# A change to a kernel

A Trainium2 kernel in Tile. Each change is traced through the code before it is run; then its result is given, and at the end why.

## The inputs

From the reference program:

~~~python
D_MODEL = 1024
BATCH = 1
SEQ = 512
DEPTH = 1
PLE_DIM = 256
MIX_W = 512
N_BRANCH = 4
POOL_WINDOWS = (2, 4, 8, 16)
POOL_GROUP = MIX_W // len(POOL_WINDOWS)
RWKV_HEAD = 64
RWKV_HEADS = MIX_W // RWKV_HEAD
RWKV_DECAY_RANK = 64
RWKV_A_RANK = 64
RWKV_G_RANK = 128
RWKV_LN_EPS = 64e-5
RWKV_IN = 3 * MIX_W + RWKV_DECAY_RANK + RWKV_A_RANK + RWKV_G_RANK
RWKV_SPLITS = [MIX_W, 2 * MIX_W, 3 * MIX_W, 3 * MIX_W + RWKV_DECAY_RANK,
               3 * MIX_W + RWKV_DECAY_RANK + RWKV_A_RANK]
SG_CHUNK = 128
SG_GROUPS = 4
SG_GROUP_W = MIX_W // SG_GROUPS
SG_LN_EPS = 1e-5
HGRN_EXPAND = 128
HGRN_HEADS = MIX_W // HGRN_EXPAND
HGRN_CHUNK = 64
GATE_FLOOR = 1e-30
D_FF = 2816
CONV_W = 3
NORM_EPS = 1e-6
COL_A = MIX_W
COL_B = RWKV_IN
COL_C = 2 * MIX_W
COL_D = 3 * MIX_W
COL_G = N_BRANCH * D_MODEL
D_IN = COL_A + COL_B + COL_C + COL_D + COL_G
IN_SPLITS = [COL_A, COL_A + COL_B, COL_A + COL_B + COL_C, COL_A + COL_B + COL_C + COL_D]
_first_inputs = setup_inputs
~~~

## The kernel

This version passes the check below. Parts that the changes do not touch are left out, as marked.

~~~python
import math
from contextlib import ExitStack, nullcontext
import concourse.bass as bass
import concourse.tile as tile
from concourse import mybir
from concourse.masks import make_identity
from concourse._compat import with_exitstack
F32 = mybir.dt.float32
F32R = mybir.dt.float32r
I32 = mybir.dt.int32
AF = mybir.ActivationFunctionType
ALU = mybir.AluOpType
AX = mybir.AxisListType
P = 128
T = 512
NT = T // P
D = 1024
KD = D // P
W = 512
KW = W // P
DFF = 2816
KF = DFF // P
PLE = 256
C = 64
NCH = T // C
WB = 256
# ... lines 27 to 32 stand in the diff
                  sg_b, hgrn_lb, hgrn_norm, w_branch, w_out, norm_ffn, ffn_up, ffn_conv, ffn_conv_b, ffn_down,
                  norm_ple, ple_proj, ple_gate, norm_final, out, dbg=None):
    nc = tc.nc
    V, S, G, PE = nc.vector, nc.scalar, nc.gpsimd, nc.tensor
    x2, p2, out2 = x[0], p[0, 0], out[0]
    w_in, pool_w, sg_w, w_branch, w_out = w_in[0], pool_w[0], sg_w[0], w_branch[0], w_out[0]
    ffn_up, ffn_down, ple_proj, ple_gate = ffn_up[0], ffn_down[0], ple_proj[0], ple_gate[0]
    cp = ctx.enter_context(tc.tile_pool(name="cp", bufs=1))
    wp = ctx.enter_context(tc.tile_pool(name="wp", bufs=1))
    hp = ctx.enter_context(tc.tile_pool(name="hp", bufs=1))
    sp = ctx.enter_context(tc.tile_pool(name="sp", bufs=2))
    pm = ctx.enter_context(tc.tile_pool(name="pm", bufs=3, space=bass.MemoryType.PSUM))
    ps = ctx.enter_context(tc.tile_pool(name="ps", bufs=5, space=bass.MemoryType.PSUM))
    dp = ctx.enter_context(tc.tile_pool(name="dp", bufs=2, space=bass.MemoryType.DRAM))
    def mm_ps(name):
        return pm.tile([P, T], F32, tag="mm", name=name)
    def sm_ps(name):
        return ps.tile([P, T], F32, tag="sm", name=name)
    def split(src, hi, lo, lo_eng=V):
        S.copy(hi, src)
        lo_eng.tensor_tensor(lo, src, hi.bitcast(F32), ALU.subtract)
# ... lines 54 to 56 left out
    def urgent(n=4000):
        return tc.high_priority(offset=n)
    def wload(src, a, b, name, early=True):
        g = max(1, 1024 // b)
        res = []
        with (tc.high_priority() if early else nullcontext()):
            for k0 in range(0, a, g):
                kn = min(g, a - k0)
                raw, hi, lo = (wp.tile([P, 1024], dt, tag=tg, name=f"{tg}_{name}{k0}", bufs=nb)
                               for tg, dt, nb in (("wr", F32, NWR), ("wh", F32R, NWS), ("wl", F32R, NWS)))
                raw, hi, lo = (t[:, :kn * b].rearrange("p (a b) -> p a b", a=kn) for t in (raw, hi, lo))
                nc.sync.dma_start(raw, src[:, k0:k0 + kn, :])
                split(raw, hi, lo)
                res += [(hi[:, k, :], lo[:, k, :]) for k in range(kn)]
        return res
    def wcols(w, c0, name, early=True):
        return wload(w[:, c0:c0 + WB].rearrange("(k p) c -> p k c", p=P), KD, WB, name, early)
    def mm3(o, l, r, first, last):
        PE.matmul(o, l[0], r[0], start=first, stop=False)
        PE.matmul(o, l[0], r[1], start=False, stop=False)
        PE.matmul(o, l[1], r[0], start=False, stop=last)
    def gemm(o, w, col, m, first=True, last=True):
        n = len(w)
        for k in range(n):
            mm3(o, [t[:, col:col + P] for t in w[k]], m[k], first and k == 0, last and k == n - 1)
    def gemm_tok(o, w, m, t):
        n = len(w)
        for k in range(n):
            mm3(o, [h[:, t * P:(t + 1) * P] for h in m[k]], w[k], k == 0, k == n - 1)
# ... lines 86 to 92 left out
    ctab = {}
    def load_cols(vecs, name, q=nc.sync):
        rows = sum(n for _, n, _ in vecs)
        st = sp.tile([P, P], F32, tag="vst", name=f"vst_{name}")
        r = 0
        for ap, n, _ in vecs:
            q.dma_start(st[r:r + n, :], ap.rearrange("(n p) -> n p", p=P))
            r += n
        pt = sm_ps(f"pvc_{name}")
        PE.transpose(pt[:, :rows], st[:rows, :], ident[:rows, :rows])
        ct = cp.tile([P, rows], F32, name=f"cols_{name}")
        V.tensor_copy(ct, pt[:, :rows])
        r = 0
        for _, n, key in vecs:
            ctab[key] = ct[:, r:r + n]
            r += n
    phA = ExitStack()
    rg = phA.enter_context(tc.tile_pool(name="rg", bufs=1))
    def rt(name, dt=F32):
        return rg.tile([P, T], dt, tag="r", name=name, bufs=NR)
# ... lines 113 to 119 stand in the diff
    for t in range(NT):
        for i in range(2):
            nc.sync.dma_start(xh[t][i], x2[t * P:(t + 1) * P, i * T:(i + 1) * T])
    load_cols([(norm_mix[0], 8, "nmix")], "a")
    hTt, hT = htile("hT")
    ss = sp.tile([P, 2, NT], F32, tag="st", name="xss")
    for t in range(NT):
# ... lines 127 to 131 left out
    S.activation(rr, rr, AF.Sqrt, scale=1.0 / D, bias=epst[:, 0:1])
# ... lines 133 to 147 left out
    R = rt("Rh")
# ... lines 149 to 164 left out
    m01 = cp.tile([P, 2], F32, name="m01")
    G.memset(m01, 0.0)
    G.memset(m01[0:64, 0:1], 1.0)
    G.memset(m01[64:128, 1:2], 1.0)
    blk64 = cp.tile([P, 2, C], F32, name="blk64")
    V.tensor_copy(blk64, m01.unsqueeze(2).broadcast_to([P, 2, C]))
    blkf = blk64.rearrange("p a b -> p (a b)")
    sid = cp.tile([P, C], F32, name="sid")
    V.tensor_tensor(sid, ident[:, 0:C], ident[:, C:P], ALU.add)
    upr = cp.tile([P, P], F32, name="upr")
# ... lines 175 to 182 stand in the diff
    V.tensor_tensor(slt, sle, sid, ALU.subtract)
    zer = cp.tile([P, C], F32, name="zer")
    G.memset(zer, 0.0)
    omu = cp.tile([P, 14], F32, name="omu")
    V.tensor_scalar(omu, ctab["mu"], -1.0, 1.0, ALU.mult, ALU.add)
    oka = cp.tile([P, 4], F32, name="oka")
    V.tensor_scalar(oka, ctab["ka"], -1.0, 1.0, ALU.mult, ALU.add)
    lbs = cp.tile([P, 6, 4], F32, name="lbs")
# ... lines 191 to 194 left out
    V.tensor_tensor(lbs[:, 3], lbs[:, 2], lbs[:, 2], ALU.subtract)
    V.tensor_scalar(lbs[:, 4], lbs[:, 3], -1.0, 1.0, ALU.mult, ALU.add)
    V.tensor_scalar(lbs[:, 5], lbs[:, 4], -1.0, None, ALU.mult)
    low, oml, noml = lbs[:, 3], lbs[:, 4], lbs[:, 5]
    merged = hp.tile([P, KD, T], F32, tag="mg", name="merged")
    bo = {}
    def branch_out(k, i, src):
# ... lines 202 to 208 stand in the diff
        pt = mm_ps(f"px{name}")
        gemm(pt, w, col, hT)
        m = rt(f"xb{name}")
        S.activation(m, pt, AF.Identity, scale=omu[:, ct:ct + 1])
        V.scalar_tensor_tensor(m[:, 1:], pt[:, :T - 1], ctab["mu"][:, ct:ct + 1], m[:, 1:], ALU.mult, ALU.add)
        return m
    lora = rg.tile([P, W], F32, tag="lora", name="lora")
    nc.sync.dma_start(lora[0:64, :], rwkv_w2[0])
    nc.sync.dma_start(lora[64:128, :], rwkv_a2[0])
    g2t = rg.tile([P, W], F32, tag="g2t", name="g2t")
# ... lines 219 to 224 stand in the diff
        S.activation(m12[0:64, :], t12[0:64, :], AF.Tanh)
# ... lines 226 to 246 stand in the diff
        E3 = ch3(E)
        pa = sm_ps(f"pa{j}")
        PE.matmul(pa, lora[64:128, j * P:(j + 1) * P], m12[64:128, :], start=True, stop=True)
        a = rt(f"a{j}")
        S.activation(a, pa, AF.Sigmoid, bias=ctab["a0"][:, js])
        kk = rt(f"kk{j}")
        S.activation(kk, k, AF.Square, scale=ctab["kk"][:, js])
        pk = sm_ps(f"pk{j}")
        PE.matmul(pk, blkf, kk, start=True, stop=True)
# ... lines 256 to 261 left out
        kp = rt(f"kp{j}")
        V.tensor_scalar(kp, a, ctab["ka"][:, js], oka[:, js], ALU.mult, ALU.add)
        V.tensor_tensor(kp, kp, k, ALU.mult)
        ard = [rg.tile([P, HC, 3 * C], F32, tag="ard", name=f"ard{j}_{i}", bufs=NA) for i in range(2)]
        for i in range(2):
            o, cs = ard[i], slice(i * HC, (i + 1) * HC)
            V.scalar_tensor_tensor(o[:, :, 1:C], kk3[:, cs, 1:], -1.0, E3[:, cs, :C - 1], ALU.mult, ALU.mult)
            V.tensor_scalar(o[:, :, 0:1], kk3[:, cs, 0:1], -1.0, None, ALU.mult)
            V.tensor_tensor(o[:, :, C:2 * C], ch3(r)[:, cs], E3[:, cs], ALU.mult)
            G.tensor_tensor(o[:, :, 2 * C:], bc(sid.unsqueeze(1), HC, C), bc(E3[:, cs, C - 1:C], HC, C), ALU.mult)
# ... lines 272 to 279 stand in the diff
        G.tensor_tensor(rkp, kp, r, ALU.mult)
        pb = sm_ps(f"pb{j}")
# ... lines 282 to 322 stand in the diff
            tv = tmp[:, :s * n].rearrange("p (a b) -> p a b", a=s)
            V.tensor_tensor(tv, U[:, 0:s, s:s + 1].broadcast_to([32, s, n]),
                            U[:, s:s + 1, s + 1:].broadcast_to([32, s, n]), ALU.mult)
            V.tensor_tensor(U[:, 0:s, s + 1:], U[:, 0:s, s + 1:], tv, ALU.add)
        Uf = U.rearrange("p a b -> p (a b)")
# ... lines 328 to 395 stand in the diff
            V.bn_stats(st6[:, c, :], Ys3[:, c, :])
            V.bn_aggr(mv[:, c, :], st6[:, c, :])
        rs = rg.tile([P, NCH], F32, tag="rs", name=f"rs_{j}")
        S.activation(rs, mv[:, :, 1], AF.Sqrt, bias=epst[:, 1:2])
        V.reciprocal(rs, rs)
        V.tensor_tensor(Ys3, Ys3, bc(mv[:, :, 0:1], NCH, C), ALU.subtract)
        V.tensor_tensor(Ys3, Ys3, bc(rs.unsqueeze(2), NCH, C), ALU.mult)
        pyt = sm_ps(f"pyt{j}")
        for c in range(NCH):
            for h in range(2):
                PE.matmul(pyt[hr(h), c * C:(c + 1) * C], Ys3[hr(h), c, :], sid[hr(h)], start=True, stop=True)
        yo = Ys
        S.activation(yo, pyt, AF.Identity, scale=ctab["lnw"][:, js], bias=ctab["lnb"][:, js])
        G.tensor_tensor(yo, yo, bv, ALU.add)
        pgt = sm_ps(f"pgt{j}")
# ... lines 411 to 464 stand in the diff
        V.tensor_scalar(z[:, :n], z[:, :n], 0.044715, 1.0, ALU.mult, ALU.add)
# ... lines 466 to 473 stand in the diff
        for g in range(4):
            PE.transpose(pwt[:, g * P:(g + 1) * P], wst[:, g, :], ident)
        wT = ft("sgwT")
        wT4 = wT.rearrange("p (a b) -> p a b", a=4)
        V.tensor_tensor(wT4, pwt.rearrange("p (a b) -> p a b", a=4), bc(upr.unsqueeze(1), 4, P), ALU.mult)
        l2 = ft("sgl2")[0:2, :]
        r2 = ft("sgr2")[0:2, :]
        G.memset(l2, 1.0)
        nc.scalar.dma_start(l2[0:1, :], sg_ln_b[0:1])
        nc.scalar.dma_start(r2[1:2, :], sg_b.rearrange("l g t -> l (g t)"))
        prs = sm_ps("sgrs")
        PE.matmul(prs[0:1, :], ones[:, 0:1], wT, start=True, stop=True)
        V.tensor_copy(r2[0:1, :], prs[0:1, :])
        pbb = sm_ps("sgbb")
        for g in range(4):
            PE.matmul(pbb[:, g * P:(g + 1) * P], l2[:, g * P:(g + 1) * P], r2[:, g * P:(g + 1) * P],
# ... lines 490 to 502 stand in the diff
        for t in range(NT):
            V.bn_stats(s6[:, t, :], vs[t])
            V.bn_aggr(mv[:, t, :], s6[:, t, :])
        S.activation(rs, mv[:, :, 1], AF.Sqrt, bias=epst[:, 2:3])
# ... lines 507 to 533 stand in the diff
            mf = c64(f"lmt{l}")
            mfv = mf.rearrange("p (b r) -> p b r", b=nb)
            G.affine_select(out=mfv, in_=ones[:, :C].rearrange("p (b r) -> p b r", b=nb),
                            pattern=[[-2 * m, nb], [0, m]], compare_op=ALU.is_ge, fill=0.0, base=0,
                            channel_multiplier=1)
            G.affine_select(out=mfv, in_=mfv, pattern=[[2 * m, nb], [0, m]], compare_op=ALU.is_ge, fill=0.0,
                            base=m - 1, channel_multiplier=-1)
            mi = rg.tile([P, C], I32, tag=f"lm{l}", name=f"lm{l}")
# ... lines 542 to 553 stand in the diff
            h = hb * 2 + hh
            pq = mm_ps(f"phq{h}")
            gemm(pq, wq, hh * P, hT)
            q = hq[h] = rt(f"hq{h}")
            S.activation(q, pq, AF.Sigmoid)
            V.tensor_tensor(q, q, pq, ALU.mult)
        wf = wcols(w_in, hc0 + W + hb * WB, f"hgf{hb}")
        for hh in range(2):
            h = hb * 2 + hh
            hs = slice(h, h + 1)
            pf = mm_ps(f"phf{h}")
            gemm(pf, wf, hh * P, hT)
            Kt = hk[h] = rt(f"hk{h}")
            S.activation(Kt, pf, AF.Sigmoid)
            g = hg[h] = rt(f"hg{h}")
            V.tensor_scalar(g, Kt, oml[:, hs], low[:, hs], ALU.mult, ALU.add)
            V.tensor_scalar(g, g, 1e-30, None, ALU.max)
            V.tensor_scalar(Kt, Kt, noml[:, hs], oml[:, hs], ALU.mult, ALU.add)
    def hgrn_head(h):
        r4 = lambda q: q.rearrange("p (t s) -> p t s", t=NT)
        hs = slice(h, h + 1)
        q, Kt, g = hq[h], hk[h], hg[h]
        pd = sm_ps(f"phd{h}")
        for t in range(NT):
            PE.matmul(pd[:, t * P:(t + 1) * P], Kt[:, t * P:(t + 1) * P], q[:, t * P:(t + 1) * P],
                      start=True, stop=True)
        AT = rt(f"hA{h}")
# ... lines 581 to 587 stand in the diff
            pl = sm_ps(f"phl{h}_{l}")[:, :NT * C]
            for t in range(NT):
                qv = Qt[:, t * P:(t + 1) * P].rearrange("p (b w r) -> p b w r", w=2, r=m)[:, :, 1, :]
                PE.matmul(pl[:, t * C:(t + 1) * C].rearrange("p (b r) -> p b r", r=m),
                          Kt[:, t * P:(t + 1) * P], qv, start=True, stop=True)
            av = AT.rearrange("p (t b w r) -> p t b w r", t=NT, w=2, r=m)[:, :, :, 1, :]
            V.copy_predicated(av, bc(lm[l].rearrange("p (b r) -> p b r", r=m).unsqueeze(1), NT, nb, m),
                              pl.rearrange("p (t b r) -> p t b r", t=NT, r=m))
            Qv = Qt.rearrange("p (b w r) -> p b w r", w=2, r=m)[:, :, 1, :]
# ... lines 597 to 603 stand in the diff
            g = gn
        A1, A2 = rt(f"hA1_{h}"), rt(f"hA2_{h}")
        p1 = sm_ps(f"ph1_{h}")
        for b in range(2):
# ... lines 608 to 614 stand in the diff
            PE.matmul(p2_[:, b * 2 * P:(b + 1) * 2 * P], Kt[:, b * P:(b + 1) * P], Qt[:, 2 * P:],
                      start=True, stop=True)
        S.copy(A2, p2_)
        po = sm_ps(f"pho{h}")
        for t in range(NT):
            terms = [(AT3[:, t, :], t)]
            if t % 2:
                terms.append((A1[:, (t // 2) * P:(t // 2 + 1) * P], t - 1))
# ... lines 623 to 629 left out
        on = rt(f"hon{h}")
        S.activation(on, po, AF.Square)
        rs = rg.tile([P, NT], F32, tag="hrs", name=f"hrs{h}", bufs=2)
        V.tensor_reduce(rs, r4(on), AX.X, ALU.add)
        S.activation(rs, rs, AF.Sqrt, scale=1.0 / P, bias=epst[:, 0:1])
        V.reciprocal(rs, rs)
        V.tensor_tensor(r4(on), r4(po), bc(rs.unsqueeze(2), NT, P), ALU.mult)
        pT = sm_ps(f"phT{h}")
        for t in range(NT):
            PE.transpose(pT[:, t * P:(t + 1) * P], on[:, t * P:(t + 1) * P], ident)
# ... lines 640 to 704 stand in the diff
        return rb.tile([P, T], dt, tag="b", name=name, bufs=NB)
    mT = [(rt(f"mTh{m}", F32R), rt(f"mTl{m}", F32R)) for m in range(KD)]
    for m in range(KD):
        split(merged[:, m, :], *mT[m], G)
    def sums(acc, name):
        pt = sm_ps(f"ps_{name}")
# ... lines 711 to 723 left out
    def scaled(dst, src, m, key, name, ring, lo_eng=G):
# ... lines 725 to 733 left out
    _, x1n = htile("x1n")
    for mb in range(4):
# ... lines 736 to 749 left out
    def split2(src, name):
        hi, lo = at(f"{name}h"), at(f"{name}l")
# ... lines 752 to 754 left out
    R = bt("R")
    S.copy(R, pR)
    def conv(pt, ct, name):
        u, c = bt(f"u{name}"), bt(f"c{name}")
        V.tensor_tensor(u, pt, R, ALU.mult)
        cs = slice(ct, ct + 1)
        S.activation(c, u, AF.Identity, scale=ctab["cw2"][:, cs], bias=ctab["cb"][:, cs])
# ... lines 762 to 785 left out
    pT = []
# ... lines 787 to 795 left out
    _, x2n = htile("x2n")
    acc2 = bt("acc2")
    for mb in range(4):
# ... lines 799 to 813 left out
    for t in range(NT):
        for n in range(2):
            po = mm_ps(f"ppp{t}_{n}")
# ... lines 817 to 819 left out
    for t in range(NT):
        for n in range(2):
            px = sm_ps(f"px2{t}_{n}")
# ... lines 823 to 831 left out
    def ple(nb, t):
        cs = slice((nb % 2) * WB, (nb % 2 + 1) * WB)
        po = mm_ps(f"ppg{nb}_{t}")[:, :WB]
        gemm_tok(po, wpg[nb], x2n, t)
        sg = bt(f"sg{nb}_{t}")[:, :WB]
        S.activation(sg, po, AF.Sigmoid, scale=r2[:, t:t + 1])
# ... lines 838 to 865 left out
def kernel(**inputs):
# ... lines 867 to 872 left out
    arrays, args = {}, []
    for name in _INS:
        a = _np.ascontiguousarray(inputs[name])
        arrays[f"in_{name}_dram"] = a
        args.append(nc.dram_tensor(f"in_{name}_dram", a.shape, _mybir.dt.from_np(a.dtype), kind="ExternalInput").ap())
    for i, (shape, dtype) in enumerate(_OUTS):
        dt = _mybir.dt.from_np(_np.dtype(dtype))
        args.append(nc.dram_tensor(f"out_{i}_dram", shape, dt, kind="ExternalOutput").ap())
# ... lines 881 to 885 left out
~~~

## The check

Each version is built for the chip and then run in the instruction-level simulator with its race detector on. The run must end, and the outputs must be finite and agree with the reference within bounds. A version can fail by a data race, a semaphore race, a deadlock, NaN or inf, wrong values, a read of memory that it has not written, or a refusal by the build. The simulator fills memory that was never written with NaN and refuses most reads of bytes that still belong to an earlier tile. Tile gives a tile its slot at its first write; tiles of one tag take their slots in the order in which the code first writes them, while other ready work may be reordered; a deadlock over slots is found when the kernel is built.

## Change 1, to the kernel above

~~~diff
--- before.py
+++ after.py
@@ -27,6 +27,13 @@
 NR, NF, NB, NWR, NWS, NBO, NA = 20, 8, 9, 3, 4, 8, 4
 NORM_EPS = 1e-6
 GELU_C = 2.0 * math.sqrt(2.0 / math.pi)
+ORDER = """
+lora w.0 x.0.1 x.0.0 x.0.2 prep.0 forms.0 pool.0 pool.1 cols inv.0 !w.1 !x.1.1 !x.1.0 !x.1.2 !prep.1 merge.0.0 merge.0.1 !chain.0 !fin.0 !forms.1 inv.1 !w.2 !x.2.1 !x.2.0 !x.2.2 !prep.2 merge.0.2 merge.0.3
+!chain.1 !fin.1 !forms.2 inv.2 sgp sgv.0 sgv.1 sgn sgu.0 sgu.1 !w.3 !x.3.1 !x.3.0 !x.3.2 !prep.3 !chain.2 !fin.2 !forms.3 inv.3 merge.2.0 merge.2.1 merge.2.2
+masks hv.0 hv.1 !chain.3 !fin.3 hg.0 merge.2.3 out !head.0 !head.1 merge.1.0 merge.1.1 hg.1 !head.2 !head.3
+merge.1.2 merge.1.3 gate.3.0 gate.3.1 gate.3.2 gate.3.3 merge.3.0 merge.3.1 merge.3.2 merge.3.3
+"""
+PHASE_B = True
 @with_exitstack
 def hybrid_kernel(ctx, tc, x, p, norm_mix, w_in, pool_w, pool_scale, rwkv_mu, rwkv_w0, rwkv_w2, rwkv_a0,
                   rwkv_a2, rwkv_g2, rwkv_kk, rwkv_ka, rwkv_rk, rwkv_ln_w, rwkv_ln_b, sg_ln_w, sg_ln_b, sg_w,
@@ -113,7 +120,7 @@
     def ft(name):
         return rg.tile([P, T], F32, tag="f", name=name, bufs=NF)
     def c64(name):
-        return rg.tile([P, C], F32, tag="c64", name=name, bufs=6)
+        return rg.tile([P, C], F32, tag="c64", name=name, bufs=2)
     xq = [rg.tile([P, T], F32, tag="bo", name=f"xq{t}", bufs=NBO) for t in range(NBO)]
     hf = [ft(f"hf{k}") for k in range(KD)]
     xh = [[rt(f"x{t}_{i}") for i in range(2)] for t in range(NT)]
@@ -175,8 +182,8 @@
     G.memset(upr, 1.0)
     G.affine_select(out=upr, in_=upr, pattern=[[1, P]], compare_op=ALU.is_ge, fill=0.0, base=0,
                     channel_multiplier=-1)
-    slt = cp.tile([P, C], F32, name="slt")
-    sle = cp.tile([P, C], F32, name="sle")
+    msk = cp.tile([P, 2 * C], F32, name="msk")
+    slt, sle = msk[:, 0:C], msk[:, C:]
     um = cp.tile([P, P], F32, name="um")
     V.tensor_tensor(um, upr, blkf, ALU.mult)
     V.tensor_tensor(sle, um[:, 0:C], um[:, C:P], ALU.add)
@@ -202,7 +209,7 @@
         hi = rg.tile([P, T], F32R, tag="bo", name=f"boh{k}_{i}", bufs=NBO)
         lo = rg.tile([P, T], F32R, tag="bo", name=f"bol{k}_{i}", bufs=NBO)
         split(src, hi, lo, G)
-        bo.setdefault(k, []).append((hi, lo))
+        bo.setdefault(k, [None] * 4)[i] = (hi, lo)
     def bc(ap, *shape):
         return ap.broadcast_to([P, *shape])
     def xb_tile(w, col, ct, name):
@@ -219,6 +226,7 @@
     nc.sync.dma_start(g2t, rwkv_g2[0])
     m12 = rg.tile([P, T], F32, tag="m12", name="m12")
     lgs = rg.tile([P, T], F32, tag="lgs", name="lgs")
+    ready = set()
     def rwkv_lora():
         wl = wcols(w_in, W + 3 * W, "lora", early=False)
         t12 = xb_tile(wl, 0, 12, "12")
@@ -226,21 +234,30 @@
         S.copy(m12[64:128, :], t12[64:128, :])
         t13 = xb_tile(wl, P, 13, "13")
         S.activation(lgs, t13, AF.Sigmoid)
+        ready.add("lora")
     def ch3(t):
         return t.rearrange("p (c s) -> p c s", c=NCH)
     def hr(h):
         return slice(h * C, (h + 1) * C)
     HC = NCH // 2
-    def bdiag(src, name):
-        o = [rt(f"{name}_{i}") for i in range(2)]
-        for i in range(2):
-            G.tensor_tensor(o[i].rearrange("p (c h s) -> p c h s", c=HC, h=2),
-                            bc(src[:, i * HC:(i + 1) * HC, :].unsqueeze(2), HC, 2, C),
-                            bc(m01.unsqueeze(1).unsqueeze(3), HC, 2, C), ALU.mult)
-        return lambda c: o[c // HC][:, (c % HC) * P:(c % HC + 1) * P]
-    rw = {}
-    def rwkv_prep(j, r, k, v, wd):
+    rw = [{} for _ in range(4)]
+    def c4(t):
+        return t.rearrange("p (c h x) -> p c h x", c=HC, h=2)
+    def rwkv_decay(j):
+        assert "lora" in ready
+        pt = sm_ps(f"pw{j}")
+        PE.matmul(pt, lora[0:64, j * P:(j + 1) * P], m12[0:64, :], start=True, stop=True)
+        wd = rt(f"wd{j}")
+        S.activation(wd, pt, AF.Sigmoid, bias=ctab["w0"][:, j:j + 1])
+        S.activation(wd, wd, AF.Exp, scale=-math.exp(-0.5))
+        rw[j]["wd"] = wd
+    def rwkv_proj(j, q):
+        c = W + q * W + j * P
+        w = wload(w_in[:, c:c + P].rearrange("(k p) c -> p k c", p=P), KD, P, f"rkv{q}_{j}", early=j > 0)
+        rw[j][q] = xb_tile(w, 0, q * 4 + j, f"{q}_{j}")
+    def rwkv_prep(j):
         js = slice(j, j + 1)
+        r, k, v, wd = (rw[j].pop(n) for n in (0, 1, 2, "wd"))
         E = rt(f"E{j}")
         for c in range(NCH):
             V.tensor_tensor_scan(E[:, c * C:(c + 1) * C], wd[:, c * C:(c + 1) * C], zer, 1.0, ALU.mult, ALU.add)
@@ -272,8 +289,6 @@
         Em = nr
         V.reciprocal(Em, E)
         V.tensor_tensor(a, kk, a, ALU.mult)
-        V.tensor_tensor(a, a, Em, ALU.mult)
-        bdB = bdiag(ch3(a), f"bdB{j}")
         rkb = rg.tile([P, P], F32, tag="rkb", name=f"rkb{j}")
         V.tensor_scalar(rkb, blkf, ctab["rk"][:, js], None, ALU.mult)
         rkp = kk
@@ -282,41 +297,55 @@
         PE.matmul(pb, rkb, rkp, start=True, stop=True)
         bv = rt(f"bv{j}")
         V.tensor_tensor(bv, pb, v, ALU.mult)
-        V.tensor_tensor(kp, kp, Em, ALU.mult)
-        bdK = bdiag(ch3(kp), f"bdK{j}")
-        pv = sm_ps(f"pv{j}")
+        BK = [c4(rt(f"BK{j}_{i}")) for i in range(2)]
+        for i in range(2):
+            cs = slice(i * HC, (i + 1) * HC)
+            V.tensor_tensor(BK[i][:, :, 0, :], ch3(a)[:, cs], ch3(Em)[:, cs], ALU.mult)
+            V.tensor_tensor(BK[i][:, :, 1, :], ch3(kp)[:, cs], ch3(Em)[:, cs], ALU.mult)
+        dec = rg.tile([C, NCH, 2], F32, tag="dec", name=f"dec{j}", bufs=2)
+        G.tensor_copy(dec[:, :, 0], E3[0:C, :, C - 1])
+        pe = sm_ps(f"pe{j}")[0:C, 0:NCH]
+        PE.matmul(pe, sid[C:P, :], E3[C:P, :, C - 1], start=True, stop=True, tile_position=(C, 0))
+        S.copy(dec[:, :, 1], pe)
+        M = [c4(rt(f"M{j}_{i}")) for i in range(2)]
+        for i in range(2):
+            pv = c4(sm_ps(f"pv{j}_{i}"))
+            for c in range(HC):
+                t0 = (i * HC + c) * C
+                for h in range(2):
+                    PE.matmul(pv[C:P, c, h, :], v[hr(h), t0:t0 + C], sid[hr(h)], start=True, stop=True,
+                              tile_position=(h * C, C))
+            S.copy(M[i][C:P], pv[C:P])
+        TA = [rt(f"TA{j}_{i}") for i in range(2)]
+        for i in range(2):
+            pm_ = sm_ps(f"pm{j}_{i}")
+            PE.matmul(pm_[0:C].rearrange("p (c x) -> p c x", c=HC), sid[C:P, :], ard[i][C:P, :, 0:2 * C],
+                      start=True, stop=True, tile_position=(C, 0))
+            S.copy(TA[i][0:C], pm_[0:C])
+        rw[j].update(ard=ard, bv=bv, BK=BK, dec=dec, M=M, TA=TA)
+    def rwkv_forms(j):
+        ard, BK = rw[j]["ard"], rw[j]["BK"]
+        AR = [rt(f"AR{j}_{i}").rearrange("p (c h x) -> p c h x", c=2, h=2) for i in range(4)]
+        BKe = [c4(rt(f"BKe{j}_{i}")) for i in range(2)]
+        scr1 = dp.tile([C, 2 * T], F32, tag="scr1", name=f"scr1_{j}")
+        s1 = scr1.rearrange("s (c h t) -> s c h t", c=NCH, h=2)
         for c in range(NCH):
+            i, ci = c // HC, c % HC
+            pg = sm_ps(f"pg{j}_{c}")[:, :6 * C].rearrange("p (h x) -> p h x", h=2)
             for h in range(2):
-                PE.matmul(pv[hr(h), c * C:(c + 1) * C], v[hr(h), c * C:(c + 1) * C], sid[hr(h)],
+                PE.matmul(pg[:, h, :], BK[i][hr(h), ci].rearrange("p q s -> p (q s)"), ard[i][hr(h), ci, :],
                           start=True, stop=True)
-        Vt = rt(f"Vt{j}")
-        S.copy(Vt, pv)
-        def forms(bd, names, masks):
-            f = [ch3(rt(f"{n}{j}")) for n in names]
-            for c0 in range(0, NCH, 2):
-                pg = sm_ps(f"pg{names[0]}{j}_{c0}")[:, :6 * C].rearrange("p (c x) -> p c x", c=2)
-                for i in range(2):
-                    PE.matmul(pg[:, i, :], bd(c0 + i), ard[c0 // HC][:, c0 % HC + i, :], start=True, stop=True)
-                for q in range(3):
-                    o, src = f[q][:, c0:c0 + 2], pg[:, :, q * C:(q + 1) * C]
-                    if masks[q] is None:
-                        S.copy(o, src)
-                    else:
-                        V.tensor_tensor(o, src, bc(masks[q].unsqueeze(1), 2, C), ALU.mult)
-            return f
-        Lr, Prb, Bb = forms(bdB, ("Lr", "Prb", "Bb"), (slt, sle, None))
-        scr1 = dp.tile([P, T], F32, tag="scr1", name=f"scr1_{j}")
-        nc.scalar.dma_start(scr1, Lr.rearrange("p c s -> p (c s)"))
+            V.tensor_tensor(AR[c // 2][:, c % 2], pg[:, :, 0:2 * C], bc(msk.unsqueeze(1), 2, 2 * C), ALU.mult)
+            S.copy(BKe[i][:, ci], pg[:, :, 2 * C:])
+            if c % 2:
+                nc.scalar.dma_start(s1[:, c - 1:c + 1], AR[c // 2][0:C, :, :, 0:C])
         U = rg.tile([32, 32, 32], F32, tag="U", name=f"U{j}")
-        s1 = scr1.rearrange("(h f s) (c g t) -> h f c s g t", h=2, f=2, c=NCH, g=2)
-        for h in range(2):
-            for f in range(2):
-                q = (nc.scalar, nc.sync)[f]
-                q.dma_start(U[(h * 2 + f) * 8:(h * 2 + f) * 8 + 8], s1[h, f, :, :, f, :])
-        Mak, Prk, Kb = forms(bdK, ("Mak", "Prk", "Kb"), (slt, sle, None))
-        rw[j] = dict(E3=E3, ard=ard, bv=bv, Vt=Vt, Lr=Lr, Prb=Prb, Bb=Bb, Mak=Mak, Prk=Prk, Kb=Kb, U=U)
+        sf = scr1.rearrange("(f s) (c g t) -> f c s g t", f=2, g=2, t=32)
+        for f in range(2):
+            (nc.scalar, nc.sync)[f].dma_start(U[f * 16:(f + 1) * 16], sf[f, :, :, f, :])
+        rw[j].update(AR=AR, BKe=BKe, U=U)
     def rwkv_inverse(j):
-        U, Lr = rw[j]["U"], rw[j]["Lr"]
+        U, AR, ard, TA = (rw[j][n] for n in ("U", "AR", "ard", "TA"))
         tmp = rg.tile([32, 16 * 16], F32, tag="Ut", name=f"Ut{j}")
         for s in range(1, 31):
             n = 31 - s
@@ -328,68 +357,80 @@
         V.memset(Uf[:, 0:1024:33], 1.0)
         scr2 = dp.tile([32, 1024], F32, tag="scr2", name=f"scr2_{j}")
         nc.scalar.dma_start(scr2, Uf)
-        TT = ch3(rt(f"TT{j}"))
-        s2 = scr2.rearrange("(b c) (s t) -> b s c t", c=NCH, s=32)
-        for b_ in range(4):
-            h0 = (b_ % 2) * 32
-            if h0:
-                G.memset(TT[b_ * 32:(b_ + 1) * 32, :, 0:32], 0.0)
-            (nc.scalar, nc.sync)[b_ % 2].dma_start(TT[b_ * 32:(b_ + 1) * 32, :, h0:h0 + 32], s2[b_])
-        Ts = rg.tile([P, NCH, 32], F32, tag="Ts", name=f"Ts{j}")
-        V.transpose(Ts, TT[:, :, 0:32])
-        Ws = rg.tile([P, NCH, 32], F32, tag="Ws", name=f"Ws{j}")
-        pw = sm_ps(f"pW{j}")[:, :NCH * 32].rearrange("p (c x) -> p c x", c=NCH)
-        pt = sm_ps(f"pT{j}")[:, :NCH * 32].rearrange("p (c x) -> p c x", c=NCH)
-        for h in range(2):
-            f0, f1 = slice(h * C, h * C + 32), slice(h * C + 32, h * C + 64)
-            for c in range(NCH):
-                PE.matmul(pw[f1, c, :], Lr[f0, c, 32:], Ts[f0, c, :], start=True, stop=True,
-                          tile_position=(h * C, h * C + 32))
-            V.tensor_copy(Ws[f1], pw[f1])
-            for c in range(NCH):
-                PE.matmul(pt[f0, c, :], Ws[f1, c, :], TT[f1, c, 32:], start=True, stop=True,
-                          tile_position=(h * C + 32, h * C))
-            V.tensor_copy(TT[f0, :, 32:], pt[f0])
+        s2 = scr2.rearrange("(f i c) (s t) -> f i s c t", f=2, i=2, s=32)
+        TT = [t[C:P].rearrange("p (c x) -> p c x", c=2 * HC) for t in TA]
+        lo, hi = slice(0, 32), slice(32, 64)
+        Ts = Ws = rg.tile([P, 2, 2 * HC, 32], F32, tag="Ts", name=f"Ts{j}")
+        for i in range(2):
+            G.memset(TT[i][hi, :, 0:32], 0.0)
+            for f in range(2):
+                (nc.scalar, nc.sync)[f].dma_start(TT[i][f * 32:f * 32 + 32, :, f * 32:f * 32 + 32], s2[f, i])
+        pw = sm_ps(f"pW{j}").rearrange("p (i c x) -> p i c x", i=2, c=2 * HC)
+        pt = sm_ps(f"pT{j}").rearrange("p (i c x) -> p i c x", i=2, c=2 * HC)
+        for i in range(2):
+            V.transpose(Ts[0:32, i], TT[i][lo, :, 0:32])
+            for c in range(2 * HC):
+                q = i * HC + c // 2
+                PE.matmul(pw[96:P, i, c, :], AR[q // 2][0:32, q % 2, c % 2, 32:C], Ts[0:32, i, c, :],
+                          start=True, stop=True, tile_position=(0, 96))
+        V.tensor_copy(Ws[96:P], pw[96:P])
+        for i in range(2):
+            for c in range(2 * HC):
+                PE.matmul(pt[C:96, i, c, :], Ws[96:P, i, c, :], TT[i][hi, c, 32:],
+                          start=True, stop=True, tile_position=(96, C))
+            V.tensor_copy(TT[i][lo, :, 32:], pt[C:96, i])
+        for q in range(4):
+            cs = slice(q % 2 * 2, q % 2 * 2 + 2)
+            G.tensor_copy(AR[q][0:C, :, 0, 0:C], ard[q // 2][0:C, cs, 0:C])
+            G.tensor_copy(AR[q][0:C, :, 1, 0:C], ch4(TA[q // 2])[0:C, cs, 0:C])
         rw[j]["TT"] = TT
+    def ch4(t):
+        return t.rearrange("p (c x) -> p c x", c=HC)
     def rwkv_chain(j):
+        ard, AR, BKe, M, TA, TT, dec = (rw[j][n] for n in ("ard", "AR", "BKe", "M", "TA", "TT", "dec"))
+        Ys = rg.tile([P, T], F32, tag="y", name=f"Ys{j}", bufs=1)
+        Ys3 = ch3(Ys)
+        for c in range(NCH):
+            i, ci = c // HC, c % HC
+            m, ar = M[i][:, ci], AR[c // 2][:, c % 2]
+            ks = slice(0 if c else C, P)
+            two = lambda t: t.rearrange("p (h x) -> p h x", h=2)
+            px = two(sm_ps(f"cx{j}_{c}")[:, :P])
+            py = sm_ps(f"cy{j}_{c}")[:, :C]
+            X = two(rg.tile([P, P], F32, tag="cX", name=f"X{j}_{c}", bufs=2))
+            for h in range(2):
+                PE.matmul(px[C:P, h, :], ar[ks, h, 0:C], m[ks, h, :], start=True, stop=True,
+                          tile_position=(ks.start, C))
+            V.tensor_copy(X[C:P], px[C:P])
+            if c:
+                for h, R in enumerate((ard[i][0:C, ci, C:2 * C], ch4(TA[i])[0:C, ci, C:])):
+                    PE.matmul(py[hr(h)], R, m[0:C, h, :], start=True, stop=False, tile_position=(0, h * C))
+                DS = two(rg.tile([C, P], F32, tag="cD", name=f"D{j}_{c}", bufs=2))
+                G.tensor_tensor(DS, m[0:C], dec[:, c, :].unsqueeze(2).broadcast_to([C, 2, C]), ALU.mult)
+            pu = two(sm_ps(f"cu{j}_{c}")[:, :P])
+            for h in range(2):
+                PE.matmul(pu[0:C, h, :], TT[i][:, 2 * ci + h, :], X[C:P, h, :], start=True, stop=True,
+                          tile_position=(C, 0))
+            V.tensor_copy(m[0:C], pu[0:C])
+            if c < NCH - 1:
+                pst = two(sm_ps(f"cs{j}_{c}")[:, :P])
+                for h in range(2):
+                    PE.matmul(pst[0:C, h, :], BKe[i][:, ci, h, :], m[:, h, :], start=True, stop=True,
+                              tile_position=(0, 0))
+                nx = M[(c + 1) // HC][0:C, (c + 1) % HC]
+                if c:
+                    V.tensor_tensor(nx, DS, pst[0:C], ALU.add)
+                else:
+                    V.tensor_copy(nx, pst[0:C])
+            for h in range(2):
+                PE.matmul(py[hr(h)], ar[:, h, C:], m[:, h, :], start=c == 0, stop=True,
+                          tile_position=(0, h * C))
+            S.copy(Ys3[:, c, :], py)
+        rw[j]["Ys"] = Ys
+    def rwkv_finish(j):
         js = slice(j, j + 1)
-        E3, ard, bv, Vt, Prb, Bb, Mak, Prk, Kb, TT = (rw[j][n] for n in (
-            "E3", "ard", "bv", "Vt", "Prb", "Bb", "Mak", "Prk", "Kb", "TT"))
-        Ys = rg.tile([P, T], F32, tag="y", name=f"Ys{j}", bufs=1)
-        Ys3, Vt3 = ch3(Ys), ch3(Vt)
-        St = Sn = None
-        for c in range(NCH):
-            A, R = (ard[c // HC][:, c % HC, q * C:(q + 1) * C] for q in range(2))
-            px = sm_ps(f"cx{j}_{c}")[:, :C]
-            for h in range(2):
-                PE.matmul(px[hr(h)], Mak[hr(h), c, :], Vt3[hr(h), c, :], start=True, stop=St is None)
-                if St is not None:
-                    PE.matmul(px[hr(h)], A[hr(h)], St[hr(h)], start=False, stop=True)
-            X = c64(f"X{j}_{c}")
-            V.tensor_copy(X, px)
-            pu = sm_ps(f"cu{j}_{c}")[:, :C]
-            for h in range(2):
-                PE.matmul(pu[hr(h)], TT[hr(h), c, :], X[hr(h)], start=True, stop=True)
-            Uc = c64(f"Uc{j}_{c}")
-            V.tensor_copy(Uc, pu)
-            if c < NCH - 1:
-                pst = sm_ps(f"cs{j}_{c}")[:, :C]
-                for h in range(2):
-                    PE.matmul(pst[hr(h)], Kb[hr(h), c, :], Vt3[hr(h), c, :], start=True, stop=False)
-                    PE.matmul(pst[hr(h)], Bb[hr(h), c, :], Uc[hr(h)], start=False, stop=True)
-                Sn = c64(f"S{j}_{c}")
-                if St is None:
-                    V.tensor_copy(Sn, pst)
-                else:
-                    V.scalar_tensor_tensor(Sn, St, E3[:, c, C - 1:C], pst, ALU.mult, ALU.add)
-            py = sm_ps(f"cy{j}_{c}")[:, :C]
-            for h in range(2):
-                PE.matmul(py[hr(h)], Prk[hr(h), c, :], Vt3[hr(h), c, :], start=True, stop=False)
-                if St is not None:
-                    PE.matmul(py[hr(h)], R[hr(h)], St[hr(h)], start=False, stop=False)
-                PE.matmul(py[hr(h)], Prb[hr(h), c, :], Uc[hr(h)], start=False, stop=True)
-            S.copy(Ys3[:, c, :], py)
-            St = Sn
+        Ys, bv = rw[j]["Ys"], rw[j]["bv"]
+        Ys3 = ch3(Ys)
         st6 = rg.tile([P, NCH, 6], F32, tag="st6", name=f"st6_{j}")
         mv = rg.tile([P, NCH, 2], F32, tag="mv", name=f"mv_{j}")
         for c in range(NCH):
@@ -411,54 +452,46 @@
         PE.matmul(pgt, g2t[:, j * P:(j + 1) * P], lgs, start=True, stop=True)
         V.tensor_tensor(yo, yo, pgt, ALU.mult)
         nc.scalar.dma_start(scr3[j * P:(j + 1) * P, :], yo)
+        rw[j]["done"] = True
     scr3 = dp.tile([W, T], F32, tag="scr3", name="scr3", bufs=1)
     def rwkv_out():
+        assert all(r["done"] for r in rw)
         for j in range(4):
             y = ft(f"ry{j}")
             nc.scalar.dma_start(y, scr3[j * P:(j + 1) * P, :])
             branch_out(1, j, y)
-    def rwkv_start(j):
-        pt = sm_ps(f"pw{j}")
-        PE.matmul(pt, lora[0:64, j * P:(j + 1) * P], m12[0:64, :], start=True, stop=True)
-        wd = rt(f"wd{j}")
-        S.activation(wd, pt, AF.Sigmoid, bias=ctab["w0"][:, j:j + 1])
-        S.activation(wd, wd, AF.Exp, scale=-math.exp(-0.5))
-        rkv = {}
-        for q in (1, 0, 2):
-            c = W + q * W + j * P
-            w = wload(w_in[:, c:c + P].rearrange("(k p) c -> p k c", p=P), KD, P, f"rkv{q}_{j}", early=j > 0)
-            rkv[q] = xb_tile(w, 0, q * 4 + j, f"{q}_{j}")
-        rwkv_prep(j, rkv[0], rkv[1], rkv[2], wd)
-    def pool_branch():
-        pw = ft("poolw").rearrange("p (a b) -> p a b", a=4)
-        nc.scalar.dma_start(pw, pool_w.rearrange("g c d -> c g d"))
-        inv = rg.tile([P, 16], F32, tag="inv", name="inv")
-        for i in range(16):
-            G.memset(inv[:, i:i + 1], 1.0 / (i + 1))
-        for gb in range(2):
-            w = wcols(w_in, gb * WB, f"pool{gb}")
-            for gg in range(2):
-                g = gb * 2 + gg
-                win = 2 << g
-                pt = mm_ps(f"ppl{g}")
-                gemm(pt, w, gg * P, hT)
-                a = ft(f"pla{g}")
-                S.copy(a, pt)
-                cur, d = a, 1
-                while d < win:
-                    nx = ft(f"pls{g}_{d}")
-                    G.tensor_copy(nx[:, :d], cur[:, :d])
-                    G.tensor_tensor(nx[:, d:], cur[:, d:], cur[:, :T - d], ALU.add)
-                    cur, d = nx, 2 * d
-                m = ft(f"plm{g}")
-                V.tensor_tensor(m[:, :win], cur[:, :win], inv[:, :win], ALU.mult)
-                V.tensor_scalar(m[:, win:], cur[:, win:], 1.0 / win, None, ALU.mult)
-                V.tensor_tensor(m, m, a, ALU.subtract)
-                po = sm_ps(f"plo{g}")
-                PE.matmul(po, pw[:, g, :], m, start=True, stop=True)
-                y = ft(f"ply{g}")
-                S.activation(y, po, AF.Copy, scale=ctab["psc"][:, g:g + 1])
-                branch_out(0, g, y)
+    pl = {}
+    def pool_group(gb):
+        if not pl:
+            pl["w"] = rg.tile([P, T], F32, tag="bo", name="poolw", bufs=NBO).rearrange("p (a b) -> p a b", a=4)
+            nc.scalar.dma_start(pl["w"], pool_w.rearrange("g c d -> c g d"))
+            pl["inv"] = rg.tile([P, 16], F32, tag="inv", name="inv")
+            for i in range(16):
+                G.memset(pl["inv"][:, i:i + 1], 1.0 / (i + 1))
+        pw, inv = pl["w"], pl["inv"]
+        w = wcols(w_in, gb * WB, f"pool{gb}")
+        for gg in range(2):
+            g = gb * 2 + gg
+            win = 2 << g
+            pt = mm_ps(f"ppl{g}")
+            gemm(pt, w, gg * P, hT)
+            a = ft(f"pla{g}")
+            S.copy(a, pt)
+            cur, d = a, 1
+            while d < win:
+                nx = ft(f"pls{g}_{d}")
+                G.tensor_copy(nx[:, :d], cur[:, :d])
+                G.tensor_tensor(nx[:, d:], cur[:, d:], cur[:, :T - d], ALU.add)
+                cur, d = nx, 2 * d
+            m = ft(f"plm{g}")
+            V.tensor_tensor(m[:, :win], cur[:, :win], inv[:, :win], ALU.mult)
+            V.tensor_scalar(m[:, win:], cur[:, win:], 1.0 / win, None, ALU.mult)
+            V.tensor_tensor(m, m, a, ALU.subtract)
+            po = sm_ps(f"plo{g}")
+            PE.matmul(po, pw[:, g, :], m, start=True, stop=True)
+            y = ft(f"ply{g}")
+            S.activation(y, po, AF.Copy, scale=ctab["psc"][:, g:g + 1])
+            branch_out(0, g, y)
     def gelu_to(dst, pt, n, name):
         z = ft(f"gz{name}")
         S.activation(z[:, :n], pt, AF.Square)
@@ -466,8 +499,9 @@
         V.tensor_tensor(z[:, :n], z[:, :n], pt, ALU.mult)
         S.activation(z[:, :n], z[:, :n], AF.Sigmoid, scale=GELU_C)
         V.tensor_tensor(dst, z[:, :n], pt, ALU.mult)
-    def sg_branch():
-        c0 = W + 1792
+    sgd = {}
+    sg0 = W + 1792
+    def sg_prep():
         wst = ft("sgw").rearrange("p (a b) -> p a b", a=4)
         nc.scalar.dma_start(wst, sg_w.rearrange("g t s -> t g s"))
         pwt = sm_ps("sgwt")
@@ -490,13 +524,16 @@
                       start=True, stop=True)
         bb = ft("sgbb")
         S.copy(bb, pbb)
-        vs = [ft(f"sgv{t}") for t in range(NT)]
-        for vb in range(2):
-            w = wcols(w_in, c0 + W + vb * WB, f"sgv{vb}")
-            for t in range(NT):
-                pt = mm_ps(f"psv{vb}_{t}")[:, :WB]
-                gemm_tok(pt, w, hT, t)
-                gelu_to(vs[t][:, vb * WB:(vb + 1) * WB], pt, WB, f"v{vb}_{t}")
+        sgd.update(wT4=wT4, bb=bb, vs=[ft(f"sgv{t}") for t in range(NT)])
+    def sg_v(vb):
+        vs = sgd["vs"]
+        w = wcols(w_in, sg0 + W + vb * WB, f"sgv{vb}")
+        for t in range(NT):
+            pt = mm_ps(f"psv{vb}_{t}")[:, :WB]
+            gemm_tok(pt, w, hT, t)
+            gelu_to(vs[t][:, vb * WB:(vb + 1) * WB], pt, WB, f"v{vb}_{t}")
+    def sg_norm():
+        vs = sgd["vs"]
         mv = rg.tile([P, NT, 2], F32, tag="sgmv", name="sgmv")
         s6 = rg.tile([P, NT, 6], F32, tag="sgs6", name="sgs6")
         rs = rg.tile([P, NT], F32, tag="sgr", name="sgr")
@@ -507,27 +544,28 @@
         V.reciprocal(rs, rs)
         for t in range(NT):
             V.tensor_scalar(vs[t], vs[t], mv[:, t, 0:1], rs[:, t:t + 1], ALU.subtract, ALU.mult)
-        for ub in range(2):
-            w = wcols(w_in, c0 + ub * WB, f"sgu{ub}")
-            for uu in range(2):
-                g = ub * 2 + uu
-                pt = mm_ps(f"psu{g}")
-                gemm(pt, w, uu * P, hT)
-                u = ft(f"sgu{g}")
-                gelu_to(u, pt, T, f"u{g}")
-                pq = sm_ps(f"psq{g}")
-                for t in range(NT):
-                    PE.matmul(pq[:, t * P:(t + 1) * P], vs[t][:, g * P:(g + 1) * P], wT4[:, g, :],
-                              start=True, stop=True)
-                y = ft(f"sgy{g}")
-                r4 = lambda q: q.rearrange("p (a b) -> p a b", a=NT)
-                V.scalar_tensor_tensor(r4(y), r4(pq), ctab["slw"][:, g:g + 1],
-                                       bc(bb[:, g * P:(g + 1) * P].unsqueeze(1), NT, P), ALU.mult, ALU.add)
-                G.tensor_tensor(y, y, u, ALU.mult)
-                branch_out(2, g, y)
+    def sg_u(ub):
+        vs, wT4, bb = sgd["vs"], sgd["wT4"], sgd["bb"]
+        w = wcols(w_in, sg0 + ub * WB, f"sgu{ub}")
+        for uu in range(2):
+            g = ub * 2 + uu
+            pt = mm_ps(f"psu{g}")
+            gemm(pt, w, uu * P, hT)
+            u = ft(f"sgu{g}")
+            gelu_to(u, pt, T, f"u{g}")
+            pq = sm_ps(f"psq{g}")
+            for t in range(NT):
+                PE.matmul(pq[:, t * P:(t + 1) * P], vs[t][:, g * P:(g + 1) * P], wT4[:, g, :],
+                          start=True, stop=True)
+            y = ft(f"sgy{g}")
+            r4 = lambda q: q.rearrange("p (a b) -> p a b", a=NT)
+            V.scalar_tensor_tensor(r4(y), r4(pq), ctab["slw"][:, g:g + 1],
+                                   bc(bb[:, g * P:(g + 1) * P].unsqueeze(1), NT, P), ALU.mult, ALU.add)
+            G.tensor_tensor(y, y, u, ALU.mult)
+            branch_out(2, g, y)
     hc0 = W + 1792 + 1024
     lm, it, hq, hk, hg = [], [], {}, {}, {}
-    def hgrn_values():
+    def hgrn_masks():
         for l in range(7):
             m = 1 << l
             nb = C // m
@@ -542,12 +580,12 @@
             V.tensor_copy(mi, mf)
             lm.append(mi)
         it.extend(rt(f"hi{t}") for t in range(NT))
-        for ib in range(2):
-            w = wcols(w_in, hc0 + 2 * W + ib * WB, f"hgi{ib}")
-            for t in range(NT):
-                pt = mm_ps(f"phi{ib}_{t}")[:, :WB]
-                gemm_tok(pt, w, hT, t)
-                S.copy(it[t][:, ib * WB:(ib + 1) * WB], pt)
+    def hgrn_v(ib):
+        w = wcols(w_in, hc0 + 2 * W + ib * WB, f"hgi{ib}")
+        for t in range(NT):
+            pt = mm_ps(f"phi{ib}_{t}")[:, :WB]
+            gemm_tok(pt, w, hT, t)
+            S.copy(it[t][:, ib * WB:(ib + 1) * WB], pt)
     def hgrn_gates(hb):
         wq = wcols(w_in, hc0 + hb * WB, f"hgq{hb}")
         for hh in range(2):
@@ -581,7 +619,7 @@
         AT3 = r4(AT)
         V.tensor_tensor(AT3, r4(pd), bc(ident.unsqueeze(1), NT, P), ALU.mult)
         Qt = rt(f"hQ{h}")
-        G.tensor_tensor(Qt, q, g, ALU.mult)
+        V.tensor_tensor(Qt, q, g, ALU.mult)
         for l in range(7):
             m = 1 << l
             nb = C // m
@@ -597,7 +635,7 @@
             Kv = Kt.rearrange("p (b w r) -> p b w r", w=2, r=m)[:, :, 0, :]
             nbt = T // (2 * m)
             tv = g[:, :2 * nbt].rearrange("p (b w) -> p b w", w=2)
-            G.tensor_tensor(Qv, Qv, bc(tv[:, :, 0:1], nbt, m), ALU.mult)
+            V.tensor_tensor(Qv, Qv, bc(tv[:, :, 0:1], nbt, m), ALU.mult)
             G.tensor_tensor(Kv, Kv, bc(tv[:, :, 1:2], nbt, m), ALU.mult)
             gn = rg.tile([P, T // 2], F32, tag="hgt", name=f"hgt{h}_{l}", bufs=2)
             G.tensor_tensor(gn[:, :nbt], tv[:, :, 0], tv[:, :, 1], ALU.mult)
@@ -608,7 +646,7 @@
             PE.matmul(p1[:, b * P:(b + 1) * P], Kt[:, 2 * b * P:(2 * b + 1) * P],
                       Qt[:, (2 * b + 1) * P:(2 * b + 2) * P], start=True, stop=True)
         S.copy(A1[:, :2 * P], p1[:, :2 * P])
-        G.tensor_tensor(Qt[:, 3 * P:], Qt[:, 3 * P:], bc(g[:, 2:3], P), ALU.mult)
+        V.tensor_tensor(Qt[:, 3 * P:], Qt[:, 3 * P:], bc(g[:, 2:3], P), ALU.mult)
         G.tensor_tensor(Kt[:, :P], Kt[:, :P], bc(g[:, 1:2], P), ALU.mult)
         p2_ = sm_ps(f"ph2_{h}")
         for b in range(2):
@@ -640,65 +678,46 @@
         y = rt(f"hy{h}")
         S.activation(y, pT, AF.Copy, scale=ctab["hn"][:, hs])
         branch_out(3, h, y)
-    def gates(k, mb, ring):
+    def gates(k, mb):
         wg = wcols(w_in, 4864 + k * D + mb * WB, f"g{k}_{mb}")
-        gts = []
+        gts[k, mb] = o = []
         for i in range(2):
             pg = mm_ps(f"pgate{k}_{mb}_{i}")
             gemm(pg, wg, i * P, hT)
-            gts.append(ring(f"gt{k}_{mb}_{i}"))
-            S.activation(gts[i], pg, AF.Sigmoid)
-        return gts
-    def merge(k, mbs=range(4), first=False, early=None):
-        for mb in mbs:
-            c = mb * WB
-            gts = early[mb] if early else gates(k, mb, ft)
-            wb = wload(w_branch[k][:, c:c + WB].rearrange("(k p) c -> p k c", p=P), KW, WB, f"br{k}_{mb}")
-            for i in range(2):
-                pb = mm_ps(f"pbr{k}_{mb}_{i}")
-                gemm(pb, wb, i * P, bo[k])
-                mo = merged[:, mb * 2 + i, :]
-                if first:
-                    V.tensor_tensor(mo, gts[i], pb, ALU.mult)
-                else:
-                    V.tensor_tensor(gts[i], gts[i], pb, ALU.mult)
-                    (V if k == 3 else G).tensor_tensor(mo, mo, gts[i], ALU.add)
-    def now(f, *args):
-        with urgent():
-            f(*args)
-    rwkv_lora()
-    rwkv_start(0)
-    pool_branch()
-    load_cols([(ffn_conv[0, i], 2 * KF, f"cw{i}") for i in range(2)], "c")
-    load_cols([(ffn_conv[0, 2], 2 * KF, "cw2"), (ffn_conv_b[0], 2 * KF, "cb")], "d")
-    rwkv_inverse(0)
-    now(rwkv_start, 1)
-    merge(0, range(0, 2), True)
-    now(rwkv_chain, 0)
-    rwkv_inverse(1)
-    now(rwkv_start, 2)
-    merge(0, range(2, 4), True)
-    now(rwkv_chain, 1)
-    sg_branch()
-    rwkv_inverse(2)
-    now(rwkv_start, 3)
-    now(rwkv_chain, 2)
-    merge(2, range(0, 3))
-    rwkv_inverse(3)
-    hgrn_values()
-    now(rwkv_chain, 3)
-    hgrn_gates(0)
-    merge(2, range(3, 4))
-    rwkv_out()
-    for h in range(2):
-        now(hgrn_head, h)
-    merge(1, range(0, 2))
-    hgrn_gates(1)
-    for h in range(2, 4):
-        now(hgrn_head, h)
-    merge(1, range(2, 4))
-    g3 = [gates(3, mb, ft) for mb in range(4)]
-    merge(3, early=g3)
+            o.append(ft(f"gt{k}_{mb}_{i}"))
+            S.activation(o[i], pg, AF.Sigmoid)
+    gts, seen = {}, set()
+    def merge(k, mb):
+        if (k, mb) not in gts:
+            gates(k, mb)
+        wb = wload(w_branch[k][:, mb * WB:(mb + 1) * WB].rearrange("(k p) c -> p k c", p=P), KW, WB, f"br{k}_{mb}")
+        for i in range(2):
+            g = gts[k, mb][i]
+            pb = mm_ps(f"pbr{k}_{mb}_{i}")
+            gemm(pb, wb, i * P, bo[k])
+            mo = merged[:, mb * 2 + i, :]
+            if (mb, i) not in seen:
+                seen.add((mb, i))
+                V.tensor_tensor(mo, g, pb, ALU.mult)
+            else:
+                V.tensor_tensor(g, g, pb, ALU.mult)
+                (V if k == 3 else G).tensor_tensor(mo, mo, g, ALU.add)
+    def conv_cols():
+        load_cols([(ffn_conv[0, i], 2 * KF, f"cw{i}") for i in range(2)], "c")
+        load_cols([(ffn_conv[0, 2], 2 * KF, "cw2"), (ffn_conv_b[0], 2 * KF, "cb")], "d")
+    tasks = dict(lora=rwkv_lora, w=rwkv_decay, x=rwkv_proj, prep=rwkv_prep, forms=rwkv_forms, inv=rwkv_inverse,
+                 chain=rwkv_chain, fin=rwkv_finish, out=rwkv_out,
+                 pool=pool_group, cols=conv_cols, sgp=sg_prep, sgv=sg_v, sgn=sg_norm, sgu=sg_u,
+                 masks=hgrn_masks, hv=hgrn_v, hg=hgrn_gates, head=hgrn_head, gate=gates, merge=merge)
+    for task in ORDER.split():
+        f, *args = task.lstrip("!").split(".")
+        with (urgent() if task[0] == "!" else nullcontext()):
+            tasks[f](*map(int, args))
+    if not PHASE_B:
+        for k in range(KD):
+            nc.sync.dma_start(out2.rearrange("a (b c) -> (a b) c", b=2)[k * P:(k + 1) * P, :], merged[:, k, :])
+        phA.close()
+        return
     def at(name, dt=F32R):
         return rb.tile([P, T], dt, tag="act", name=name, bufs=2 * KF)
     def bt(name, dt=F32):
~~~

### Trace

1. Hunks in order.
 - ORDER and PHASE_B are added. Tag `c64` goes from 6 to 2 buffers. `slt`/`sle` become halves of `msk` [P,128].
 - `bo[k]` becomes an indexed list.
 - `rwkv_start` splits into decay and proj. `bdiag` and `Vt` go; BK, dec, M and TA arrive, with PSUM tiles pe, pv and pm.
 - Forms use AR (4), BKe (2), scr1 [64,1024], and K=64 matmuls into pg.
 - The inverse uses TA rows 64:128 as TT, and one tile `Ts = Ws`.
 - The chain uses stacked state M, tags `cX`/`cD`, and explicit tile positions. `rwkv_finish` is split off.
 - `poolw` moves to tag `bo`. sg, hgrn and merge are cut into tasks. Three kinds of `Qt` multiply move from G to V.

2. ORDER. `lora` precedes `w.0`, so `assert "lora" in ready` holds. Each `prep.j` follows `w.j` and x.j.0/1/2. `out` follows `!fin.3`. Merges 0.x come first, and `seen` makes each first trip write `merged`. gate.3.0 to gate.3.3 fill `gts` before merge.3.x. No name is read before it is bound.

3. Tag `bo`, 8 slots: does `poolw` overfill it? Pool groups 0..2 hold 6, plus poolw = 7. The last read of poolw is `PE.matmul(po, pw[:, g, :], m` for g=3. `y`, and hence boh0_3/bol0_3, depend on that read, so the count is 6+2=8. This closes.

4. Tag `r`, 20 slots. `prep.1` precedes `chain.0`, and `sm` tiles are first written in code order, so all of prep.1's `sm` tiles must be first written before chain.0's. Block 0 holds bv 1, AR 4, BKe 2, M 2, TA 2 = 11. Prep 1 while making kp: r, k, v, E, a, kk, nr, kp = 8, giving 19. While making BK: v, E, a, Em, kp, bv, BK0, BK1 = 8, again 19. For M and TA: v, bv, BK 2, M 2, TA 2 = 8. One slot is spare, or none if `Rh` lives on. Lines 256-261 are left out. The printed lines show no cycle, and `chain` itself takes no `r` slot.

5. Is every byte of TA written? `S.copy(TA[i][0:C], pm_[0:C])` writes rows 0:64, N = 4·128 = 512, one bank. In rows 64:128, the DMAs fill 64:96 columns 0:32 and 96:128 columns 32:64. The memset fills 96:128 columns 0:32. `V.tensor_copy(TT[i][lo, :, 32:], pt[C:96, i])` fills the rest. Nothing is missing.

6. Scratch. `s1[:, c-1:c+1]` is [64,2,2,64], matching `AR[c // 2][0:C, :, :, 0:C]`. `sf[f, :, :, f, :]` is [16,32,32] into U[16f:16f+16]. scr2 rows (f i c) = 2·2·8 = 32; `s2[f, i]` gives [32,8,32], the shape of the TT slice. Index 8i+2ci+h equals 2c+h. Correct.

7. Chain values.
 - c=0: `ks = slice(64, P)`, so px = Mak·V only, and the unwritten m[0:64] is not read. pu then writes U into m[0:64] before the K=128 pst and py reads.
 - c=3: i=0; `nx = M[1][0:C, 0]`.
 - c=7: no pst; py takes R·S from the old m[0:64], then Prb·U + Prk·V with start=False.
 - The old-state readers (px, R matmuls, DS) come before `V.tensor_copy(m[0:C], pu[0:C])` in code, and Tile orders that overwrite after them.
 - AR rows 0:64, columns 0:64 become A after L is used by pw and scr1. `dec` supplies E at the chunk's end, and the third block of `ard` scales BKe. The algebra agrees with the removed form.
 - Each py half opens with start=True on its own quadrants 0-1 or 2-3, so neither half's clear touches the other's bits.

8. Operands. Ts sits on partitions 0:32 and Ws on 96:128 of one tile, so they are disjoint. G touches only SBUF (`m`, `dec`, `ard`, `TA`). The V multiplies take `Qt` and `g` on the same partitions. `V.tensor_tensor(nx, DS, pst[0:C]` has only one PSUM input. All legal.

9. Space: cX +1024 B, cD +1024 B, dec +128 B, Ts 2048 B against the old Ts + Ws 2048 B, c64 −1024 B. Growth is about 1 KiB; the total cannot be formed from the printed lines.

10. PSUM row tiles. In the removed code pg was fed by block-diagonal K=128 operands, and pv wrote `pv[hr(h)]`, so row half h went to column half h, in different quadrants. The new code has:
 `PE.matmul(pv[C:P, c, h, :], v[hr(h), t0:t0 + C], sid[hr(h)], ... tile_position=(h * C, C))`.
 For c=0: h=0 uses array rows 0-63, h=1 rows 64-127. Both write partitions 64:128 of the one pv bank, columns 0:64 and 64:128. That is one bank and the same quadrants 2 and 3, from two row tiles. It repeats for c=1..3, both i, all j.

11. Does anything order the pair? Both are TensorE instructions on one PSUM tile. The Trainium skill's PSUM page says different row tiles may not access one bank at the same time, that software must synchronise them, and that two row tiles of one tiling mode writing one bank × quadrant raise a collision (status 1004 at four or more fp32 columns). Disjoint columns do not help, as the rule goes by bank and quadrant. The tensor engine page has matmuls on distinct row groups starting about 4 ns apart, so in-order completion does not separate them. Within Tile, two TensorE instructions get queue order only. No printed semaphore or other-engine step sits between h=0 and h=1.

12. The same in forms: `PE.matmul(pg[:, h, :], BK[i][hr(h), ci]..., ard[i][hr(h), ci, :]` has K=64, M=128, N=192. h=0 is row tile 0, h=1 row tile 64, both onto all 128 partitions of one bank. With 192 columns each, the overlap is long. It happens 8 times per j, 32 in all.

13. Other new matmuls. pe, pm and cu use only row tile 64. pW uses (0,96) only, pT (96,64) only. px within a chunk keeps one row start. py's K=64 and K=128 products both use rows 0-63, so they share array rows. These do not repeat the fault.

14. Weighing: data flow, slot counts and coverage close. The slot budget of step 4 is tight but shows no cycle. The one fault the printed lines support is the unordered pair of row tiles in one bank × quadrant. It is met first in prep.0 at pv and again in forms.0 at pg. The forecast is a PSUM bank conflict; the doubt is whether the race detector models this pairing. If it does not, the numbers should come out right.

Verdict before the run: it fails with a data race (chance of passing: 36 in 100).

### Result

The version failed with a data race.

~~~text
PsumBankConflict: PSUM bank conflict (core 0): PE WRITE(pv0_0_515) and the earlier PE WRITE(pv0_0_515) both use PSUM bank 6, partitions 64-95, and nothing orders them: the earlier instruction is PE instruction #244 and engine PE is only synchronized with PE instructions through #209. PSUM collision: two Tensor Engine matmuls from different row tiles (stationary operands at SBUF partitions 0 and 64, tiling mode 64x64) write the same PSUM bank quadrant (partitions 64-127 and 64-127) without ordering. The PE array runs different row tiles of one tiling mode concurrently; on trn2 this is NRT error 1004 (PSUM_COLLISION) at 4 or more fp32 columns per matmul and silently wrong sums at 1-2 columns.
Prior Instruction I-516 :  PE Matmult out=[dt.float32@pv0_0_515_set+32768:[[512, 64], [1, 64]]] in=[dt.float32@sid_247_set:[[64, 64], [1, 64]], dt.float32@xb2_0_455_set:[[512, 64], [1, 64]]] start_tensor_calc=True stop_tensor_calc=True tile_size=(64, 64) tile_position=(0, 64) 
Current Instruction I-517 :  PE Matmult out=[dt.float32@pv0_0_515_set+32832:[[512, 64], [1, 64]]] in=[dt.float32@sid_247_set+4096:[[64, 64], [1, 64]], dt.float32@xb2_0_455_set+32768:[[512, 64], [1, 64]]] start_tensor_calc=True stop_tensor_calc=True tile_size=(64, 64) tile_position=(64, 64) 
~~~

## Trying a fix

Steps 10 to 12 found it. I-516 and I-517 are pv0_0's h=0 and h=1 matmuls, stationary partitions 0 and 64, both writing bank 6, partitions 64-127. A repair needs one PSUM tile per row tile; pg needs it as well.

~~~diff
--- before.py
+++ after.py
@@ -309,12 +309,11 @@
         S.copy(dec[:, :, 1], pe)
         M = [c4(rt(f"M{j}_{i}")) for i in range(2)]
-        for i in range(2):
-            pv = c4(sm_ps(f"pv{j}_{i}"))
-            for c in range(HC):
-                t0 = (i * HC + c) * C
-                for h in range(2):
-                    PE.matmul(pv[C:P, c, h, :], v[hr(h), t0:t0 + C], sid[hr(h)], start=True, stop=True,
-                              tile_position=(h * C, C))
-            S.copy(M[i][C:P], pv[C:P])
+        for h in range(2):
+            pv = ch3(sm_ps(f"pv{j}_{h}"))
+            for c in range(NCH):
+                PE.matmul(pv[C:P, c, :], v[hr(h), c * C:(c + 1) * C], sid[hr(h)], start=True, stop=True,
+                          tile_position=(h * C, C))
+            for i in range(2):
+                S.copy(M[i][C:P, :, h, :], pv[C:P, i * HC:(i + 1) * HC, :])
         TA = [rt(f"TA{j}_{i}") for i in range(2)]
         for i in range(2):
@@ -330,14 +329,14 @@
         scr1 = dp.tile([C, 2 * T], F32, tag="scr1", name=f"scr1_{j}")
         s1 = scr1.rearrange("s (c h t) -> s c h t", c=NCH, h=2)
-        for c in range(NCH):
+        for c in range(0, NCH, 2):
             i, ci = c // HC, c % HC
-            pg = sm_ps(f"pg{j}_{c}")[:, :6 * C].rearrange("p (h x) -> p h x", h=2)
             for h in range(2):
-                PE.matmul(pg[:, h, :], BK[i][hr(h), ci].rearrange("p q s -> p (q s)"), ard[i][hr(h), ci, :],
-                          start=True, stop=True)
-            V.tensor_tensor(AR[c // 2][:, c % 2], pg[:, :, 0:2 * C], bc(msk.unsqueeze(1), 2, 2 * C), ALU.mult)
-            S.copy(BKe[i][:, ci], pg[:, :, 2 * C:])
-            if c % 2:
-                nc.scalar.dma_start(s1[:, c - 1:c + 1], AR[c // 2][0:C, :, :, 0:C])
+                pg = sm_ps(f"pg{j}_{c}_{h}")[:, :6 * C].rearrange("p (c x) -> p c x", c=2)
+                for e in range(2):
+                    PE.matmul(pg[:, e, :], BK[i][hr(h), ci + e].rearrange("p q s -> p (q s)"),
+                              ard[i][hr(h), ci + e, :], start=True, stop=True)
+                V.tensor_tensor(AR[c // 2][:, :, h, :], pg[:, :, 0:2 * C], bc(msk.unsqueeze(1), 2, 2 * C), ALU.mult)
+                S.copy(BKe[i][:, ci:ci + 2, h, :], pg[:, :, 2 * C:])
+            nc.scalar.dma_start(s1[:, c:c + 2], AR[c // 2][0:C, :, :, 0:C])
         U = rg.tile([32, 32, 32], F32, tag="U", name=f"U{j}")
         sf = scr1.rearrange("(f s) (c g t) -> f c s g t", f=2, g=2, t=32)
~~~

Each pv and pg tile now takes matmuls from one row half only, and two live tiles never share a bank. The tile counts stay at two pv and eight pg per block, with the same elements written, so slots and space hold. The printed inverse and chain matmuls keep one row start per bank and quadrant. The run stopped early, so a fault in the inverse, the chain or the changed views could still be hidden. Passing is the likelier outcome. Chance of passing: 77 in 100.

The patched version passed the check.

The run confirms that the build and the simulator accept the patched version, with finite outputs within bounds; it was not run on a chip. The patch cures the fault: each `pv` and `pg` tile takes one row half. No run tested the `pg` hunk alone, so its need rests on the rule. One PSUM tile per row tile is one repair, not the only one, as the text before the run has it: a real wait between the two row tiles' writes, or for `pv` other quadrants for each row half as in the removed code, would meet the rule too. It gives up single-copy evacuation: `pv` now takes four `S.copy` calls per block, not two. The printed lines show no further place to mend.

## Why change 1 failed

Different row tiles of one tiling mode run concurrently, so issue order does not order their writes, and the conflict is counted per PSUM bank and quadrant. The message and the Trainium skill's PSUM page both give this rule.

Before the change, `pv[hr(h), ...]` gave each row half its own quadrants, and `pg` used K=128 block-diagonal operands.

A chip is harmed too: that page reports error 1004 at four or more fp32 columns, and here there are 64.

The trace in hindsight. The forecast was right. Steps 10 and 11 decided it, and both hold.

Step 12's second site, `pg`, recounts correctly. The stopped run never reported it, and the patched version removes it. The doubt in step 14, whether the detector models this pairing, is settled by the message.

Step 4 rested partly on left-out lines 256-261, and step 9 formed no total. The patched version builds with the same `r` tiles and tags, so it shows neither a slot deadlock nor a lack of space. Its matching outputs support the algebra of steps 5 to 7 in the simulator.

To carry over. When matmuls are changed to read separate partition ranges with K of 64 or 32, list for each PSUM bank and quadrant the row tiles that write it. Two different row tiles of one tiling mode without a wait between them can collide, even in disjoint columns and though both are TensorE instructions in program order.
